# A change to a kernel

A Trainium2 kernel in raw Bass. Each change is traced through the code before it is run; then its result is given, and at the end why.

## The inputs

From the reference program:

~~~python
D_MODEL = 1024
BATCH = 1
SEQ = 1024
DEPTH = 1
DEC_BATCH = 8
DEC_SEQ = 1
PAST_LEN = 4096
PAGE_SIZE = 128
MIX_WIDTH = 2 * D_MODEL
GROUP_WIDTH = MIX_WIDTH // 4
POOL_WINDOWS = (2, 4, 8, 16)
POOL_GC = GROUP_WIDTH // len(POOL_WINDOWS)
POOL_BUF = max(POOL_WINDOWS) - 1
ML_HEADS = 4
ML_DK = GROUP_WIDTH // ML_HEADS
ML_DV = GROUP_WIDTH // ML_HEADS
ML_CHUNK = 128
SB_HEADS = 8
SB_DIM = GROUP_WIDTH // SB_HEADS
SB_BLOCK = 128
N_MEM = 256
MEM_HEADS = 4
MEM_DIM = GROUP_WIDTH // MEM_HEADS
EPS = 1e-6
IN_SPLITS = (GROUP_WIDTH, GROUP_WIDTH,
             GROUP_WIDTH, GROUP_WIDTH, GROUP_WIDTH, ML_HEADS, ML_HEADS, GROUP_WIDTH, GROUP_WIDTH,
             GROUP_WIDTH, GROUP_WIDTH, GROUP_WIDTH, GROUP_WIDTH,
             GROUP_WIDTH, GROUP_WIDTH)
IN_COLS = sum(IN_SPLITS)
SPLIT_POINTS = tuple(int(s) for s in np.cumsum(IN_SPLITS)[:-1])
kernel_name = "hymba_pool_mlstm_stickbreak_memxattn_step"
~~~

The reference program's inputs, by name, type and shape:

~~~text
x_prompt: float32 [1, 1024, 1024]
x_sample: float32 [8, 1, 1024]
mem_prompt: float32 [1, 256, 1024]
state_pool_buf: float32 [1, 8, 15, 512]
state_mlstm_C: float32 [1, 8, 4, 128, 128]
state_mlstm_n: float32 [1, 8, 4, 128]
state_mlstm_m: float32 [1, 8, 4]
cache_sb_k: float32 [1, 320, 128, 8, 64]
cache_sb_v: float32 [1, 320, 128, 8, 64]
cache_mem_k: float32 [1, 8, 256, 4, 128]
cache_mem_v: float32 [1, 8, 256, 4, 128]
page_table: int32 [8, 32]
norm_pre: float32 [1, 1024]
norm_post: float32 [1, 1024]
w_in: float32 [1, 1024, 6664]
pool_w: float32 [1, 4, 128, 128]
pool_scale: float32 [1, 512]
mlstm_gate_bias: float32 [1, 2, 4]
mlstm_norm: float32 [1, 512]
sb_logit_bias: float32 [1, 8]
mem_norm: float32 [1, 1024]
w_mem_kv: float32 [1, 1024, 1024]
w_out: float32 [1, 2048, 1024]
~~~

## The kernel

This version passes the check below. Parts that the changes do not touch are left out, as marked.

~~~python
from contextlib import ExitStack, contextmanager
import concourse.bass as bass
from concourse import mybir
ALU = mybir.AluOpType
ACT = mybir.ActivationFunctionType
AXX = mybir.AxisListType.X
F32 = mybir.dt.float32
F32R = mybir.dt.float32r
I32 = mybir.dt.int32
P = 128
DM = 1024
KT = DM // P
T = 1024
NB = 8
NT = T + NB
CH = NT // 3
GW = 512
GT = GW // P
# ... lines 19 to 21 left out
NPG = PAST // PAGE
SBH, SBD = 8, 64
SCORE_SCALE = SBD ** -0.5
MLH, DK = 4, 128
NMEM = 256
# ... lines 27 to 40 left out
    before = nc.snapshot_sems()
# ... lines 42 to 136 left out
        before = sum(g < j for g in self.gates)
# ... lines 138 to 184 left out
class Shared:
    def __init__(self, ctx, nc, k):
# ... lines 187 to 189 left out
        self.tiles += [("V", 0), ("K", 0), ("Q", 0)]
        for i in range(GT - 1):
            self.tiles += [("K", i + 1), ("G", i), ("Q", i + 1), ("V", i + 1)]
        self.tiles += [("G", GT - 1)]
        self.tile_of = {t: j for j, t in enumerate(self.tiles)}
        self.kT, self.qT, self.vT = sb("kT", [P, 2, NT]), sb("qT", [P, 2, NT]), sb("vT", [P, NT])
        self.page_A = sb("page_A", [P, 1, NPG, SBH])
        self.stream = TileStream(ctx, nc, "c", self.memory, [self.tile_of["G", i] for i in range(GT)], k.xh, k.xl,
                                 k.bank[0:2], k.bank[6:8])
        self.keys = PagedScores(ctx, nc, k, "cp", 0, GT, 4, [k.bank[7]] * GT, self.page_A)
        self.first_columns = {"K": C_K, "Q": C_Q, "V": C_V, "G": C_G}
# ... lines 201 to 209 left out
def first_stage(nc, ctx, k, c):
# ... lines 211 to 221 left out
    x_new, vT, k_tok = sb("x_new", [P, KT, NB]), sb("m_vT", [P, 2, NMEM]), sb("m_k_tok", [P, 2, 2, P])
# ... lines 223 to 242 left out
    with nc.Block() as block:
# ... lines 244 to 273 left out
        def _(act):
# ... lines 275 to 294 left out
            def take_memory(j):
# ... lines 296 to 298 left out
                stream.take(act, j, 0, k.mem_kT[:, h, :] if name == "MK" else vT[:, h % 2, :], ACT.Copy)
# ... lines 300 to 312 left out
            for n, (dst, scale) in enumerate(((c.vT, 1.0), (c.kT[:, 0], 1.0), (c.qT[:, 0], SCORE_SCALE))):
# ... lines 314 to 318 left out
        def _(dve):
# ... lines 320 to 348 left out
            for r in range(NR):
# ... lines 350 to 352 left out
                if r == SAMPLE:
                    dve.wait_ge(lo_done, 2 * r + 2)
                    nc.vector.tensor_tensor(x_new[:], k.xh[:, :, T:NT].bitcast(F32), k.xl[:, :, T:NT].bitcast(F32),
# ... lines 356 to 397 left out
        def _(pe):
            keys.setup_tensor(pe)
            def turn_rows(r):
                n = row_tiles[r][1]
                pe.wait_ge(normed_done, r + 1)
                for q in range(2):
                    if r >= 2:
                        pe.wait_ge(lo_done, 2 * (r - 2) + q + 1)
                    for kk in range(4 * q, 4 * q + 4):
                        last = nc.tensor.transpose(psum[(2 * r + q) % 4][:, kk % 4, 0:n],
                                                   normed[0:n, r % R, kk * P:(kk + 1) * P], k.ident[0:n, 0:n])
                    last.then_inc(turned, 1)
            def turn_memory(h):
# ... lines 411 to 413 left out
                for n, src in enumerate((k.mem_kT[:, h], vT[:, h % 2])):
                    for b in range(2):
                        last = nc.tensor.transpose(m_quad[:, 2 * n + b, :], src[:, b * P:(b + 1) * P], k.ident[:])
# ... lines 417 to 449 left out
def stick_breaking_prompt(nc, ctx, k, c_shared):
    sb = lambda name, shape, dt=F32: ctx.enter_context(nc.sbuf_tensor("c_" + name, shape, dt))
    sem = lambda name: nc.alloc_semaphore("c_" + name)
    kT, qT, vT, page_A, stream, keys = (c_shared.kT, c_shared.qT, c_shared.vT, c_shared.page_A, c_shared.stream,
                                        c_shared.keys)
    tiles, tile_of, M = c_shared.tiles, c_shared.tile_of, c_shared.memory
    bias = keys.bias
    k_tok, v_tok = sb("k_tok", [P, TB, P]), sb("v_tok", [P, TB, P])
    mix = sb("mix", [P, NT])
    new_tok = sb("new_tok", [NB, 2, P])
    minus = sb("minus_bias", [P, SBH])
    W = 512
    KB = W // P
# ... lines 463 to 466 left out
    NU = len(pieces)
    LAST = GT * NU
    HALF = next(u for u, (q, c) in enumerate(pieces) if q == KB)
    wide = lambda q, c: W if c < q // KB else (q % KB + 1) * P
    diagonal = lambda q, c: c == q // KB
    piece = lambda g: (g // NU,) + pieces[g % NU]
    chunk_of = {}
    for i in range(GT):
        for n, t in enumerate((("K", i + 1), ("G", i), ("Q", i + 1), ("V", i + 1))):
            if t in tile_of:
                for c in range(3):
                    chunk_of[i * NU + 3 * n + c] = (t, tile_of[t], c)
# ... lines 479 to 481 left out
    A_turned, AT_ready, weighted = sem("A_turned"), sem("AT_ready"), sem("weighted")
    tok_turned, tok_taken = sem("tok_turned"), sem("tok_taken")
# ... lines 484 to 489 left out
    Z, TURN, Y = k.bank[3:5], (k.bank[5], k.bank[2]), k.bank[6]
    quad = lambda bank: bank[:, :].rearrange("p (b t) -> p b t", b=4)
    REDUCES = (2, 1, 2, 1, 2, 1, 2, 1, 2, 1, 1, 0)
    GROUPS = (4, 5, 6, 7, 8, 9, 10, 11)
    V_TURNED, NEW_TURNED, K_TURNED = 2, 3, 4
    with nc.Block() as block:
        @block.sync
        def _(sp):
            def load_tile(j):
                c_shared.load_tile(sp, k, M + j)
            def load_keys(i, first, end):
                if i < GT:
                    for r in range(first, end):
                        keys.load_keys(sp, i, r)
            def load_query(i):
                if i < GT:
                    keys.load_query(sp, i)
            def load_values(i, first, end):
                for r in range(first, end if i < GT else first):
                    values.load_values(sp, i, r, keys.page_ids)
            load_tile(4)
            load_keys(0, FIRST_KEYS + 4, NP)
            values.setup_sync(sp)
            load_query(1)
            load_keys(1, 0, 4)
            load_values(0, 0, 4)
            for i in range(GT):
                load_keys(i + 1, 4, 6)
                load_tile(4 * i + 5)
                load_keys(i + 1, 6, 9)
                sp.wait_ge(tok_taken, 5 * i + 2)
                sp.sem_inc(sending, 1)
                sp.dma_start(k.sb_v_prompt[:, :, i * P:(i + 1) * P], v_tok[:]).then_inc(v_out, 16)
                load_keys(i + 1, 9, 10)
                load_tile(4 * i + 6)
                load_values(i, 4, 6)
                sp.wait_ge(tok_taken, 5 * i + 3)
                sp.sem_inc(sending, 1)
                sp.dma_start(k.sb_k_sample[:, i * P:(i + 1) * P], new_tok[:, 0]).then_inc(new_out, 16)
                sp.dma_start(k.sb_v_sample[:, i * P:(i + 1) * P], new_tok[:, 1]).then_inc(new_out, 16)
                load_keys(i + 1, 10, 12)
                load_values(i, 6, 8)
                sp.wait_ge(tok_taken, 5 * i + 5)
                sp.sem_inc(sending, 1)
                sp.dma_start(k.sb_k_prompt[:, :, i * P:(i + 1) * P], k_tok[:]).then_inc(k_out, 16)
                load_keys(i + 1, 12, 13)
                load_values(i, 8, 10)
                load_keys(i + 1, 13, 15)
                load_tile(4 * i + 7)
                load_values(i, 10, 12)
                load_keys(i + 1, 15, NP)
                load_values(i, 12, 14)
                load_query(i + 2)
                load_keys(i + 2, 0, 2)
                load_values(i, 14, NP)
                load_tile(4 * i + 8)
                load_keys(i + 2, 2, 4)
                load_values(i + 1, 0, 4)
            sp.wait_ge(v_out, 16 * GT)
            sp.wait_ge(k_out, 16 * GT)
            sp.wait_ge(new_out, 32 * GT)
        @block.scalar
        def _(act):
            def take(t, j, c):
                name, i = t
                columns = slice(c * CH, (c + 1) * CH)
                if name == "V":
                    if c == 0 and i:
                        act.wait_ge(tok_turned, 5 * i - 2)
                    stream.take(act, j, c, vT[:, columns], ACT.Copy)
                if name == "K":
                    if c == 0 and i > 1:
                        act.wait_ge(scored, 2 * NU * (i - 1))
                        act.wait_ge(tok_turned, 5 * (i - 1))
                    stream.take(act, j, c, kT[:, i % 2, columns], ACT.Copy)
                if name == "Q":
                    if c == 0 and i > 1:
                        act.wait_ge(scored, 2 * NU * (i - 1))
                    stream.take(act, j, c, qT[:, i % 2, columns], ACT.Copy, scale=SCORE_SCALE)
                if name == "G":
                    if i and c < 2:
                        act.wait_ge(mix_out[c], 16 * i)
                    if i and c == 2:
# ... lines 573 to 579 stand in the diff
                if n >= RK:
# ... lines 581 to 586 stand in the diff
                                     bias=bias[:, 2 * i + h:2 * i + h + 1]).then_inc(sig_ready, 1)
            def take_turned(n):
                i, q, c = piece(n // 2)
                w = wide(q, c)
                act.wait_ge(A_turned, n + 1)
                if n >= RT:
                    act.wait_ge(weighted, n - RT + 1)
                nc.scalar.activation(AT[:, n % RT, 0:w], TURN[n % 2][:, 0:w], ACT.Copy).then_inc(AT_ready, 1)
            load_tables(nc, act, SIGMOID)
            act.wait_ge(minus_set, 1)
# ... lines 597 to 610 stand in the diff
                    for q in range(2):
                        act.wait_ge(tok_turned, 5 * i + q + 1)
                        nc.scalar.activation(v_tok[:, 4 * q:4 * q + 4, :], quad(TURN[q]), ACT.Copy).then_inc(tok_taken, 1)
                if u == NEW_TURNED and i < GT:
                    act.wait_ge(tok_turned, 5 * i + 3)
                    if i:
                        act.wait_ge(new_out, 32 * i)
                    nc.scalar.activation(new_tok[:].rearrange("p a b -> p (a b)"), TURN[0][0:NB, 0:2 * P], ACT.Copy).then_inc(tok_taken, 1)
                if u == K_TURNED and i < GT:
                    if i:
                        act.wait_ge(k_out, 16 * i)
# ... lines 622 to 627 stand in the diff
                    load_tables(nc, act, LN_EXP)
                    act.wait_ge(values.weighed.sem, values.weighed.at(i, 0))
                    keys.weights(act, i)
                    load_tables(nc, act, SIGMOID)
                if g == 1 or u == NU - 1 and i + 1 < GT:
                    load_tables(nc, act, LN_EXP)
                    keys.softplus_tail(act, 0 if g == 1 else i + 1)
                    load_tables(nc, act, SIGMOID)
        @block.vector
        def _(dve):
            values.setup_vector(dve)
            nc.vector.memset(left[:], 0.0).then_inc(left_set, 1)
            nc.vector.memset(keep[:, :, W:W + 1], 1.0).then_inc(ones_set, 1)
            nc.vector.tensor_scalar(minus[:], bias[:], -1.0, None, ALU.mult).then_inc(minus_set, 1)
            dve.wait_ge(left_set, 1)
            dve.wait_ge(ones_set, 1)
            def products_left(n):
                i, q, c = piece(n // 2)
                w = wide(q, c)
                dve.wait_ge(keep_ready, n + 1)
                if n >= RL:
                    dve.wait_ge(A_ready, n - RL + 1)
                if n >= 2:
                    dve.wait_ge(left_ready, n - 1)
                if diagonal(q, c):
                    nc.vector.tensor_tensor_scan(left[:, n % RL, W - w:W][:, ::-1], keep[:, n % RK, W - w:W][:, ::-1],
                                                 k.ones512[:, 0:w], 1.0, ALU.mult, ALU.min).then_inc(left_ready, 1)
                else:
                    start = W - wide(q, c + 1)
                    nc.vector.tensor_tensor_scan(left[:, n % RL, :][:, ::-1], keep[:, n % RK, :][:, ::-1],
                                                 k.ones512[:, 0:W + 1], left[:, (n - 2) % RL, start:start + 1],
                                                 ALU.mult, ALU.min).then_inc(left_ready, 1)
            def weights(n):
                i, q, c = piece(n // 2)
                w = wide(q, c)
                dve.wait_ge(sig_ready, n + 1)
                dve.wait_ge(left_ready, n + 1)
                nc.vector.tensor_tensor(A[:, n % RA, 0:w], A[:, n % RA, 0:w], left[:, n % RL, W - w + 1:W + 1],
                                        ALU.mult).then_inc(A_ready, 1)
            def gate(i, half):
                dve.wait_ge(weighted, 2 * NU * i + (2 * NU if half else 2 * HALF))
                dve.wait_ge(gated, 3 * i + 3)
                m = mix[:, half * W:(half + 1) * W]
                nc.vector.tensor_tensor(m, Y[:, :], m, ALU.mult).then_inc(y_taken, 1)
            def open_gate(j, c, i):
                dve.wait_ge(gate_open, 3 * i + c + 1)
                m = mix[:, c * CH:(c + 1) * CH]
                nc.vector.tensor_tensor(m, stream.bank(j, c), m, ALU.mult).then_inc(gated, 1)
                if c == 2:
                    dve.wait_ge(gated, 3 * i + 3)
                    nc.vector.tensor_copy(k.new_mix[:, i + 2 * GT, :], mix[:, T:NT]).then_inc(new_kept, 1)
            reduced = [FIRST_KEYS] + [0] * GT
            def reduce_keys(i, count):
                if i < GT:
                    for r in range(reduced[i], reduced[i] + count):
                        keys.reduce_keys(dve, i, r)
                    reduced[i] += count
            for g in range(LAST + 3):
                i, u = g // NU, g % NU
                if u == V_TURNED + 1 and i:
                    gate(i - 1, 1)
                if u == HALF + 3:
                    gate(i, 0)
                if g < LAST:
                    products_left(2 * g)
                    products_left(2 * g + 1)
                    weights(2 * g)
                    weights(2 * g + 1)
                if g in chunk_of and chunk_of[g][0][0] == "G":
                    open_gate(chunk_of[g][1], chunk_of[g][2], i)
                if u % 3 == 0 and M + 4 * i + 4 + u // 3 < len(tiles):
                    stream.split_lo(dve, M + 4 * i + 4 + u // 3)
                if u == 0 and i:
                    values.take_partial(dve, i - 1)
                if u == 1 and i:
                    values.keep(dve, i - 1)
                if u == 2 and i < GT:
                    keys.exponents(dve, i)
                if g == 0:
                    reduce_keys(0, NP - FIRST_KEYS)
                    keys.add_bias(dve, 0)
                if i < GT:
                    reduce_keys(i + 1, REDUCES[u])
                if u == NU - 2 and i + 1 < GT:
                    keys.add_bias(dve, i + 1)
                if g == 1 or u == NU - 1 and i + 1 < GT:
                    keys.softplus(dve, 0 if g == 1 else i + 1)
            gate(GT - 1, 1)
        @block.gpsimd
        def _(pool):
            values.setup_pool(pool)
            def store(i, half):
                pool.wait_ge(y_taken, 2 * i + half + 1)
                pool.sem_inc(storing, 1)
                columns = slice(half * W, (half + 1) * W)
                pool.dma_start(k.mix_dram[i + 2 * GT, :, columns], mix[:, columns]).then_inc(mix_out[half], 16)
            for r in range(FIRST_KEYS, NP):
                keys.multiply_keys(pool, 0, r)
            for i in range(GT):
                for r in range(NP):
                    if r == 5 and i:
                        store(i - 1, 1)
                    if r == 12:
                        store(i, 0)
                    if i + 1 < GT:
                        keys.multiply_keys(pool, i + 1, r)
            store(GT - 1, 1)
            pool.wait_ge(mix_out[0], 16 * GT)
            pool.wait_ge(mix_out[1], 16 * GT)
        @block.tensor
        def _(pe):
            values.setup_tensor(pe)
            def scores(g):
                i, q, c = piece(g)
                w = wide(q, c)
                if g % NU == 0:
                    stream.wait_taken(pe, max(tile_of["K", i], tile_of["Q", i]), 2)
                if g:
                    pe.wait_ge(sig_ready, 2 * g)
                for h in range(2):
                    hs = slice(SBD * h, SBD * (h + 1))
                    last = nc.tensor.matmul(Z[h][:, 0:w], qT[hs, i % 2, q * P:(q + 1) * P],
                                            kT[hs, i % 2, c * W:c * W + w], start=True, stop=not diagonal(q, c))
                    if not diagonal(q, c):
                        last.then_inc(scored, 1)
                if diagonal(q, c):
                    for h in range(2):
# ... lines 755 to 762 stand in the diff
                    if n >= 2:
                        pe.wait_ge(AT_ready, n - 1)
                    for b in range(wide(q, c) // P):
                        last = nc.tensor.transpose(quad(TURN[h])[:, b, :], A[:, n % RA, b * P:(b + 1) * P], k.ident[:])
                    last.then_inc(A_turned, 1)
            def weigh(g):
                i, q, c = piece(g)
                if q == 0 and i:
                    pe.wait_ge(y_taken, 2 * i)
                if q == KB and diagonal(q, c):
                    pe.wait_ge(y_taken, 2 * i + 1)
                pe.wait_ge(tok_taken, 5 * i + 2)
                pe.wait_ge(AT_ready, 2 * g + 2)
                blocks = wide(q, c) // P
                for b in reversed(range(blocks)):
                    for h in range(2):
                        hs = slice(SBD * h, SBD * (h + 1))
                        last = nc.tensor.matmul(Y[hs, (q % KB) * P:(q % KB + 1) * P], v_tok[:, c * KB + b, hs],
                                                AT[:, (2 * g + h) % RT, b * P:(b + 1) * P],
                                                start=diagonal(q, c) and b == blocks - 1, stop=c == 0 and b == 0,
                                                skip_group_check=True)
                        if b == 0:
                            last.then_inc(weighted, 1)
            def turn_tokens(src, tile, taken, g):
# ... lines 787 to 794 stand in the diff
            for g in range(LAST + 3):
                i, u = g // NU, g % NU
                if g < LAST:
                    scores(g)
                if g in chunk_of:
# ... lines 800 to 822 stand in the diff
                    values.weigh(pe, i, 2 * GROUPS.index(u))
def constants(nc, ctx, k):
    sb = lambda name, shape, dt=F32: ctx.enter_context(nc.sbuf_tensor(name, shape, dt))
    k.ident = sb("ident", [P, P])
    k.from_here = sb("from_here", [P, P])
    k.ones = sb("ones", [P, P])
    masked = sb("masked", [P, P])
    k.ident_r, k.masked_r = sb("ident_r", [P, P], F32R), sb("masked_r", [P, P], F32R)
    k.up_to = sb("up_to", [P, P])
    k.ones512 = sb("ones512", [P, 513])
    k.fold = sb("fold", [P, NB])
    k.eps = sb("eps", [P, 1])
    k.within = sb("within", [P, SBH * NPG])
    k.EPS_SET, k.IDENT_SET, k.FOLD_SET = 1, 3, 16
    def fill(pool):
        filled = k.filled
        nc.gpsimd.memset(k.eps[:], EPS).then_inc(filled, 1)
        nc.gpsimd.memset(k.ident[:], 0.0).then_inc(filled, 1)
        pool.wait_ge(filled, 2)
        nc.gpsimd.affine_select(out=k.ident[:], in_=k.ident[:], compare_op=ALU.not_equal, fill=1.0,
                                base=0, pattern=[[-1, P]], channel_multiplier=1).then_inc(filled, 1)
        for tile, value in ((k.from_here, 1.0), (k.ones, 1.0), (masked, 0.0),
                            (k.up_to, 0.0), (k.ones512, 1.0), (k.fold, 0.0)):
            nc.gpsimd.memset(tile[:], value).then_inc(filled, 1)
        pool.wait_ge(filled, 9)
        nc.gpsimd.affine_select(out=k.from_here[:], in_=k.from_here[:], compare_op=ALU.is_ge, fill=0.0,
                                base=0, pattern=[[-1, P]], channel_multiplier=1).then_inc(filled, 1)
        nc.gpsimd.affine_select(out=masked[:], in_=masked[:], compare_op=ALU.is_gt, fill=FAR,
                                base=0, pattern=[[-1, P]], channel_multiplier=1).then_inc(filled, 1)
        nc.gpsimd.affine_select(out=k.up_to[:], in_=k.up_to[:], compare_op=ALU.is_ge, fill=FAR,
                                base=0, pattern=[[1, P]], channel_multiplier=-1).then_inc(filled, 1)
        for g in range(4):
            nc.gpsimd.affine_select(out=k.fold[:], in_=k.fold[:], compare_op=ALU.not_equal, fill=1.0, base=-32 * g,
                                    pattern=[[-1, NB]], channel_multiplier=1).then_inc(filled, 1)
            pool.wait_ge(filled, 13 + g)
        nc.gpsimd.memset(k.within[:], 1.0).then_inc(filled, 1)
        pool.wait_ge(filled, 17)
        nc.gpsimd.memset(k.within[:].rearrange("p (h r) -> p h r", r=NPG)[:, :, 0:1], 0.0).then_inc(filled, 1)
        nc.gpsimd.tensor_copy(k.ident_r[:], k.ident[:]).then_inc(filled, 1)
        nc.gpsimd.tensor_copy(k.masked_r[:], masked[:]).then_inc(filled, 1)
    k.fill = fill
def memory_and_pooling(nc, ctx, k, output_start):
    sb = lambda name, shape, dt=F32: ctx.enter_context(nc.sbuf_tensor("d_" + name, shape, dt))
    S = lambda name, per, unit=1: Signal(ctx, nc, "d_" + name, per, unit)
    sem = lambda name: nc.alloc_semaphore("d_" + name)
    proj = Projection(ctx, nc, "d", 4, 2, k.xh, k.xl, k.bank[0:2])
    UNITS, UB = TB // 2, 2
    UT = UB * P
    PAD = 2 ** MLH
    MB = NMEM // P
    qT = sb("qT", [P, NT])
    kT, v_tok = sb("kT", [P, NMEM]), sb("v_tok", [P, MB, P])
    prob, probT = sb("prob", [P, 2, UB, NMEM]), sb("probT", [P, 2, MB, UT])
    top, total, inv = sb("top", [P, 2, UB]), sb("total", [P, 2, UB]), sb("inv", [P, 2, UB])
    q_diag = probT[:].rearrange("p s m t -> p (s m t)").rearrange("p (b d) -> p b d", b=NB)
    cache = sb("cache", [P, NB, MB, P])
    s_col, new_prob = sb("s_col", [P, MB, NB]), sb("new_prob", [NB, NMEM])
    new_top, new_total, new_inv = sb("new_top", [NB, 1]), sb("new_total", [NB, 1]), sb("new_inv", [NB, 1])
    new_probT = sb("new_probT", [P, MB, NB])
    u = sb("u", [P, PAD + NT])
    sums = [sb("sums0", [P, PAD + T]), sb("sums1", [P, PAD + T])]
    pooled = sums[0]
    mix_d, mix_a = sb("mix_d", [P, NT]), sb("mix_a", [P, NT])
    pooled_new = sb("pooled_new", [P, NB])
    buf_rows = sb("buf_rows", [NB * POOL_BUF, P])
    new_sums = [sb(f"new_sums{n}", [P, NB, PAD]) for n in range(2)]
    edge = sb("edge", [P, PAD])
    inv_count, adds = sb("inv_count", [P, MLH, PAD]), sb("adds", [P, MLH, MLH])
    inv_count_g, adds_g = sb("inv_count_g", [P, PAD]), sb("adds_g", [P, MLH])
    scale_all, scale = sb("scale_all", [P, MLH]), sb("scale", [P, 1])
    pool_w = sb("pool_w", [P, P])
    out_rows = sb("out_rows", [POOL_BUF + NB, P])
    NO = POOL_BUF + NB
    quad = lambda bank: bank[:, :].rearrange("p (b t) -> p b t", b=4)
    pair = lambda bank: bank[:, :].rearrange("p (b t) -> p b t", b=2)
    B3, B4, B5, B6, B7 = k.bank[3:8]
    SC, TP = (B3, B4), (B5, B6)
    page_ids, ids_in = sb("page_ids", [1, NB * NPG], I32), sem("ids_in")
    paged = PagedValues(ctx, nc, k, "dp", GT, NB - GT, 4, k.bank[2], k.page_A)
    WEIGHED_BEFORE = {(0, 2): 0, (1, 0): 1, (1, 1): 2, (2, 0): 3, (2, 1): 4, (2, 2): 5, (3, 1): 6, (3, 2): 7}
# ... lines 903 to 916 left out
    with nc.Block() as block:
# ... lines 918 to 1025 left out
        def _(dve):
# ... lines 1027 to 1033 left out
            for i in range(MLH):
# ... lines 1035 to 1049 left out
                def take_turned(n):
                    dve.wait_ge(turned.sem, turned.at(i, n + 1))
                    dve.wait_ge(weighted.sem, weighted.at(i, n - 1))
                    nc.vector.tensor_copy(probT[:, n % 2], pair(TP[n % 2])).then_inc(turned_taken.sem, 1)
# ... lines 1054 to 1061 left out
                nc.vector.tensor_copy(kT[:], k.mem_kT[:, bass.ds(i, 1), :].rearrange("p a t -> p (a t)")).then_inc(small_set.sem, 1)
# ... lines 1063 to 1069 left out
                for b in range(NB):
                    last = nc.vector.tensor_scalar(q_diag[:, b, :], k.ident[:], qT[:, T + b:T + b + 1], None, ALU.mult)
# ... lines 1072 to 1090 left out
                take_turned(0)
                take_turned(1)
# ... lines 1093 to 1106 left out
                nc.vector.tensor_copy(new_sums[0][:, :, POOL_BUF:PAD],
                                      u[:, PAD + T:PAD + NT].rearrange("p (b o) -> p b o", o=1)).then_inc(buf_taken.sem, 1)
# ... lines 1109 to 1111 left out
                take_turned(2)
                take_turned(3)
# ... lines 1114 to 1133 left out
                nc.vector.scalar_tensor_tensor(out=pooled_new[:], in0=new_sums[0][:, :, PAD - 1], scalar=whole,
                                               in1=u[:, PAD + T:PAD + NT], op0=ALU.mult, op1=ALU.subtract)\
# ... lines 1136 to 1141 left out
                nc.vector.tensor_tensor(new_mix(3), B4[:, 0:NB], mix_d[:, T:NT], ALU.mult).then_inc(new_gated.sem, 1)
                dve.wait_ge(proj.taken.sem, proj.taken.at(i, 12))
                for c, (bank, a, b) in enumerate(((B5, 0, 512), (B6, 512, T), (B3, T, NT))):
# ... lines 1145 to 1151 left out
        def _(pe):
# ... lines 1153 to 1156 left out
            def pages(i, j, c):
                if (j, c) == (0, 1) and i:
                    paged.gather(pe, i - 1)
                if (j, c) in WEIGHED_BEFORE:
                    paged.weigh(pe, i, 2 * WEIGHED_BEFORE[j, c])
            for i in range(MLH):
                def score(n):
                    pe.wait_ge(exp_done.sem, exp_done.at(i, n - 1))
                    for b in range(UB):
                        t0 = (UB * n + b) * P
                        last = nc.tensor.matmul(pair(SC[n % 2])[:, b, :], qT[:, t0:t0 + P], kT[:], start=True, stop=True)
                    last.then_inc(scored.sem, 1)
                def turn(n):
                    pe.wait_ge(prob_ready.sem, prob_ready.at(i, n + 1))
                    pe.wait_ge(turned_taken.sem, turned_taken.at(i, n - 1))
                    for m in range(MB):
                        for b in range(UB):
                            last = nc.tensor.transpose(pair(TP[n % 2])[:, m, b * P:(b + 1) * P],
                                                       prob[:, n % 2, b, m * P:(m + 1) * P], k.ident[:])
                    last.then_inc(turned.sem, 1)
                def weigh(n):
                    pe.wait_ge(turned_taken.sem, turned_taken.at(i, n + 1))
                    if n % 2 == 0:
                        pe.wait_ge(y_taken.sem, y_taken.at(i, n // 2))
                    for m in range(MB):
                        last = nc.tensor.matmul(pair(B7)[:, n % 2, :], v_tok[:, m, :], probT[:, n % 2, m, :],
                                                start=(m == 0), stop=(m == MB - 1))
                    last.then_inc(weighted.sem, 1)
# ... lines 1185 to 1199 left out
                for m in range(MB):
                    last = nc.tensor.transpose(B7[0:NB, m * P:(m + 1) * P], s_col[:, m, :], k.ident[:])
# ... lines 1202 to 1211 left out
                nc.tensor.transpose(B3[:, 0:NB * POOL_BUF], buf_rows[:], k.ident[0:NB * POOL_BUF, 0:NB * POOL_BUF])\
# ... lines 1213 to 1215 left out
                nc.tensor.transpose(B3[0:NO, P:2 * P], u[:, PAD + T - POOL_BUF:PAD + NT], k.ident[:]).then_inc(u_turned.sem, 1)
                for m in range(MB):
                    last = nc.tensor.transpose(B3[:, 256 + m * NB:256 + (m + 1) * NB], new_prob[:, m * P:(m + 1) * P],
                                               k.ident[0:NB, 0:NB])
                last.then_inc(new_back.sem, 1)
                weigh(0)
                weigh(1)
                proj.multiply(pe, i, 3, before=pages)
                weigh(2)
                weigh(3)
# ... lines 1226 to 1238 left out
def mlstm_gates(nc, ctx, k):
# ... lines 1240 to 1244 left out
    gates, biased, gate_bias = sb("gates", [P, NT]), sb("biased", [G, NT]), sb("gate_bias", [G, 1])
# ... lines 1246 to 1264 left out
    with nc.Block() as block:
        @block.sync
        def _(sp):
# ... lines 1268 to 1273 left out
            sp.dma_start(k.new_gates_dram, biased[:, T:NT]).then_inc(to_dram, 16)
# ... lines 1275 to 1364 left out
        def _(pe):
# ... lines 1366 to 1368 left out
            nc.tensor.transpose(tiny[0:1, 0:R], ends[:, 0:1], k.ident[0:R, 0:R])
            nc.tensor.transpose(tiny[0:1, R:2 * R], ends[:, 1:2], k.ident[0:R, 0:R]).then_inc(turned, 1)
            pe.wait_ge(dve_row, 11)
            nc.tensor.transpose(tiny[0:R, 3 * R:3 * R + 1], m_prev_row[:], k.ident[0:1, 0:1]).then_inc(turned, 1)
            pe.wait_ge(turned, 3)
            nc.tensor.transpose(k.bank[4][:, 0:R], a[:], k.ident[0:R, 0:R])
            nc.tensor.transpose(k.bank[4][:, P:P + R], n_rows[:], k.ident[0:R, 0:R]).then_inc(turned, 1)
def mlstm(nc, ctx, k):
    sb = lambda name, shape, dt=F32: ctx.enter_context(nc.sbuf_tensor("b_" + name, shape, dt))
    S = lambda name, per, unit=1: Signal(ctx, nc, "b_" + name, per, unit)
# ... lines 1379 to 1383 left out
    kT, vT, qT, sig = (sb(n, [P, NT]) for n in ("kT", "vT", "qT", "sig"))
# ... lines 1385 to 1387 left out
    W = sb("W", [P, TB, P])
# ... lines 1389 to 1397 left out
    mix = sb("mix", [P, NT])
    h, sq, ln, rstd = sb("h", [P, NT]), sb("sq", [P, NT]), sb("ln", [P, NT]), sb("rstd", [P, NT])
# ... lines 1400 to 1415 left out
    turned, tok_taken = S("turned", 4), S("tok_taken", 4)
# ... lines 1417 to 1425 left out
    with nc.Block() as block:
# ... lines 1427 to 1467 left out
        def _(act):
# ... lines 1469 to 1479 left out
            def reciprocal_root(i):
# ... lines 1481 to 1483 left out
                nc.scalar.activation(ln[:, T:NT], TINY[:, 2 * NB:3 * NB], ACT.Ln, scale=1.0 / P,
# ... lines 1485 to 1491 left out
            for i in range(MLH):
                final = i == MLH - 1
                act.wait_ge(k_new_ready.sem, k_new_ready.at(i, 0))
                for c in range(3):
                    take(i, K_, c, kT, ACT.Copy, DK ** -0.5)
# ... lines 1497 to 1500 left out
                for c in range(3):
                    take(i, V_, c, vT, ACT.Copy)
# ... lines 1503 to 1540 left out
        def _(dve):
            for s in (proj.lo_ready, w_arg, tok_taken, W_sum, W_arg, SW_ready, C_ready, qw_ready, diag_ready,
# ... lines 1543 to 1556 left out
            def mixed_rows(i):
# ... lines 1558 to 1564 left out
                nc.vector.tensor_copy(k.new_mix[:, i + GT, :], mix[:, T:NT]).then_inc(new_kept.sem, 1)
# ... lines 1566 to 1570 left out
            for i in range(MLH):
# ... lines 1572 to 1593 left out
                for q in range(2):
                    dve.wait_ge(turned.sem, turned.at(i, q + 1))
                    w = w_col[:, 4 * q:4 * q + 4].rearrange("p (c o) -> p c o", o=1).to_broadcast([P, 4, P])
                    nc.vector.tensor_tensor(kw_tok[:, 4 * q:4 * q + 4, :], quad(halves[q]), w,
                                            ALU.mult).then_inc(tok_taken.sem, 1)
                dve.wait_ge(proj.taken.sem, proj.taken.at(0, 3 * tile(i, V_) + 3))
                nc.vector.tensor_tensor(v_diag[:], k.ident[:].rearrange("p (o t) -> p o t", o=1).to_broadcast([P, NB, P]),
                                        vT[:, T:NT].rearrange("p (b o) -> p b o", o=1).to_broadcast([P, NB, P]),
                                        ALU.mult).then_inc(diag_ready.sem, 1)
                for q in range(2):
                    dve.wait_ge(turned.sem, turned.at(i, q + 3))
                    nc.vector.tensor_copy(v_tok[:, 4 * q:4 * q + 4, 0:P], quad(halves[q])).then_inc(tok_taken.sem, 1)
                split(i, O_)
                nc.vector.tensor_tensor(k_new[:], kT[:, T:NT], new_row(i, 0), ALU.mult).then_inc(k_new_ready.sem, 1)
# ... lines 1608 to 1632 left out
                nc.vector.tensor_tensor(qn[:], n_new[:, 0:NB], qT[:, T:NT], ALU.mult).then_inc(n_new_ready.sem, 1)
                dve.wait_ge(C_in.sem, C_in.at(i, 1))
                wide = new_row(i, 1).rearrange("p (b o) -> p b o", o=1).to_broadcast([P, NB, P])
                nc.vector.tensor_tensor(C_old[:], C_old[:], wide, ALU.mult).then_inc(carried.sem, 1)
# ... lines 1637 to 1658 left out
                for n, first, end in groups:
                    both = NUM[n][:, 0:(end - first) * (P + 1)].rearrange("p (c v) -> p c v", v=P + 1)
                    wide = inv[:, 1, first:end].rearrange("p (c o) -> p c o", o=1).to_broadcast([P, end - first, P])
                    nc.vector.tensor_tensor(h_tok[:, first:end, :], both[:, :, 0:P], wide, ALU.mult).then_inc(h_tok_ready.sem, 1)
# ... lines 1663 to 1671 left out
                nc.vector.tensor_tensor(h[:, T:NT], TINY[:, 0:NB], new_inv[:, 1, :], ALU.mult).then_inc(h_new.sem, 1)
                dve.wait_ge(h_new.sem, h_new.at(i, 1))
                dve.wait_ge(proj.taken.sem, proj.taken.at(0, 3 * tile(i, O_) + 3))
                nc.vector.tensor_tensor(h[:, T:NT], h[:, T:NT], sig[:, T:NT], ALU.mult).then_inc(h_ready.sem, 1)
# ... lines 1676 to 1713 left out
        def _(pe):
# ... lines 1715 to 1717 left out
            nc.tensor.transpose(HI[:, 0:MLH * TB], k.e_rows[:], k.ident[0:MLH * TB, 0:MLH * TB]).then_inc(e_turned, 1)
            def multiply(i, n, hooks={}):
                proj.multiply(pe, 0, tile(i, n), before=lambda _, j, c: hooks[c]() if c in hooks else None)
            for i in range(MLH):
                def turn(src, q, done):
                    if done:
                        pe.wait_ge(tok_taken.sem, tok_taken.at(i, q + 1))
                    elif i == 0:
                        pe.wait_ge(e_kept, 1)
                    for b in range(4):
                        last = nc.tensor.transpose(quad(halves[q])[:, b, :], src[:, (4 * q + b) * P:(4 * q + b + 1) * P],
                                                   k.ident[:])
                    last.then_inc(turned.sem, 1)
                def turn_values():
                    pe.wait_ge(proj.taken.sem, proj.taken.at(0, 3 * tile(i, V_) + 3))
                    for q in range(2):
                        turn(vT, q, True)
# ... lines 1735 to 1741 left out
                def turn_back():
                    pe.wait_ge(h_tok_ready.sem, h_tok_ready.at(i, 3))
                    for q in range(2):
                        for b in range(4):
                            last = nc.tensor.transpose(quad(back[q])[:, b, :], h_tok[:, 4 * q + b, :], k.ident[:])
                        last.then_inc(h_turned.sem, 1)
                def sum_squares():
# ... lines 1749 to 1751 left out
                    nc.tensor.matmul(TINY[:, 2 * NB:3 * NB], k.ones[:], sq[:, T:NT], start=True,
# ... lines 1753 to 1762 left out
                for q in range(2):
                    turn(kT, q, False)
                multiply(i, Q_, {1: turn_values})
                pe.wait_ge(tok_taken.sem, tok_taken.at(i, 4))
# ... lines 1767 to 1773 left out
                for c in range(TB):
                    last = nc.tensor.matmul(quad(halves[c // 4])[:, c % 4, :], kT[:, c * P:(c + 1) * P],
# ... lines 1776 to 1793 left out
                nc.tensor.transpose(N_TURN[0:NB + 1, :], n_new[:], k.ident[:]).then_inc(n_turned.sem, 1)
                multiply(i, G_, {1: turn_back, 2: sum_squares})
class PagedScores:
    PAIRS = NPG // 2
    def __init__(self, ctx, nc, k, tag, first, count, ring, sums, weights):
        sb = lambda name, shape, dt=F32: ctx.enter_context(nc.sbuf_tensor(f"{tag}_{name}", shape, dt))
        S = lambda name, per, unit=1: Signal(ctx, nc, f"{tag}_{name}", per, unit)
# ... lines 1801 to 1855 left out
    def add_bias(self, dve, i):
# ... lines 1857 to 1859 left out
        wide = self.bias[:].rearrange("p (h o) -> p h o", o=1).to_broadcast([P, SBH, NPG])
        self.nc.vector.tensor_tensor(self.z[:, i % 2], self.z[:, i % 2], wide, ALU.add).then_inc(self.biased.sem, 1)
# ... lines 1862 to 1897 left out
class PagedValues:
    PAIRS = NPG // 2
    def __init__(self, ctx, nc, k, tag, first, count, ring, partial, weights):
        sb = lambda name, shape, dt=F32: ctx.enter_context(nc.sbuf_tensor(f"{tag}_{name}", shape, dt))
        S = lambda name, per, unit=1: Signal(ctx, nc, f"{tag}_{name}", per, unit)
# ... lines 1903 to 1910 left out
        self.gather_done, self.kept = S("gather_done", 1), S("y_kept", 1)
# ... lines 1912 to 1927 left out
    def setup_vector(self, dve):
        for s in (self.rows_taken, self.kept):
# ... lines 1930 to 1944 left out
    def weigh(self, pe, i, r):
        if r == 0:
            pe.wait_ge(self.kept.sem, self.kept.at(i, 0))
        for t in (r, r + 1):
            s = t % self.ring
            pe.wait_ge(self.V_in[s].sem, self.V_in[s].at(i, 2 * (t // self.ring + 1)))
        for t in (r, r + 1):
            for e in range(2):
                p = 2 * t + e
                g = 32 * (p % 4)
                last = self.nc.tensor.matmul(self.PARTIAL[g:g + SBH, :], self.A[:, i % self.A.shape[1], p, :],
                                             self.values[:, t % self.ring, e, :], start=(p < 4), stop=(p >= NPG - 4),
                                             skip_group_check=True)
            last.then_inc(self.weighed.sem, 1)
# ... lines 1959 to 1970 left out
    def keep(self, dve, i):
        dve.wait_ge(self.gather_done.sem, self.gather_done.at(i, 1))
        self.nc.vector.tensor_copy(self.k.y_new[:, :, i + self.first],
                                   self.PARTIAL[:, 0:GT]).then_inc(self.kept.sem, 1)
# ... lines 1975 to 1993 left out
def output(nc, ctx, k, begun):
# ... lines 1995 to 2025 left out
    with nc.Block() as block:
# ... lines 2027 to 2209 left out
        def _(pe):
# ... lines 2211 to 2216 left out
            def piece(b, c):
                for e in range(WC):
                    for h in range(2):
                        product(b, WC * ORDER[c] + e, h, c == 0 and e == 0, c == NW - 1 and e == WC - 1)
# ... lines 2221 to 2232 left out
            for c in range(NW):
# ... lines 2234 to 2242 left out
                piece(0, c)
                if c == LAG + 1:
                    mix_ready(1)
                    piece(1, 0)
                if c > LAG:
                    piece(1, c - LAG)
            for c in range(NW - LAG, NW):
                piece(1, c)
# ... lines 2251 to 2253 left out
            for b in range(2, TB):
# ... lines 2255 to 2257 left out
                if b < TB - 1:
                    for c in range(NW):
                        piece(b, c)
# ... lines 2261 to 2312 left out
def build(nc, ins, outs):
    k = Operands(nc, ins, outs)
    with ExitStack() as ctx:
        sb = lambda name, shape, dt=F32: ctx.enter_context(nc.sbuf_tensor(name, shape, dt))
        k.bank = [ctx.enter_context(nc.psum_tensor(f"bank{n}", [P, 512], F32)) for n in range(8)]
# ... lines 2318 to 2323 left out
        k.xh, k.xl = (normed.enter_context(nc.sbuf_tensor(name, [P, KT, NT], F32R)) for name in ("xh", "xl"))
# ... lines 2325 to 2331 left out
        k.page_A = normed.enter_context(nc.sbuf_tensor("page_A", [P, NB - GT, NPG, SBH], F32))
# ... lines 2333 to 2359 left out
~~~

## The check

Each version is built for the chip and then run in the instruction-level simulator with its race detector on. The run must end, and the outputs must be finite and agree with the reference within bounds. A version can fail by a data race, a semaphore race, a deadlock, NaN or inf, wrong values, a read of memory that it has not written, or a refusal by the build. The simulator fills memory that was never written with NaN and refuses most reads of bytes that still belong to an earlier tile.

## Change 1, to the kernel above

~~~diff
--- before.py
+++ after.py
@@ -573,7 +573,7 @@
                         act.wait_ge(new_kept, i)
                     act.wait_ge(stream.projected, stream.made(j) + c + 1)
                     nc.scalar.activation(mix[:, columns], stream.bank(j, c), ACT.Sigmoid).then_inc(gate_open, 1)
-            def sigmoids(n):
+            def kept(n):
                 i, q, c = piece(n // 2)
                 h, w = n % 2, wide(q, c)
                 act.wait_ge(scored, n + 1)
@@ -581,6 +581,9 @@
                     act.wait_ge(left_ready, n - RK + 1)
                 nc.scalar.activation(keep[:, n % RK, W - w:W], Z[h][:, 0:w], ACT.Sigmoid, scale=-1.0,
                                      bias=minus[:, 2 * i + h:2 * i + h + 1]).then_inc(keep_ready, 1)
+            def stopped(n):
+                i, q, c = piece(n // 2)
+                h, w = n % 2, wide(q, c)
                 if n >= RA:
                     act.wait_ge(A_turned, n - RA + 1)
                 nc.scalar.activation(A[:, n % RA, 0:w], Z[h][:, 0:w], ACT.Sigmoid,
@@ -597,14 +600,14 @@
             act.wait_ge(ones_set, 1)
             for g in range(LAST + 3):
                 i, u = g // NU, g % NU
+                tokens = i < GT and u in (V_TURNED, NEW_TURNED, K_TURNED)
                 if g < LAST:
-                    sigmoids(2 * g)
-                    sigmoids(2 * g + 1)
+                    for n in (2 * g, 2 * g + 1):
+                        kept(n)
+                        if not tokens:
+                            stopped(n)
                 if g in chunk_of:
                     take(*chunk_of[g])
-                if 2 <= g < LAST + 2:
-                    take_turned(2 * g - 4)
-                    take_turned(2 * g - 3)
                 if u == V_TURNED and i < GT:
                     if i:
                         act.wait_ge(v_out, 16 * i)
@@ -622,6 +625,12 @@
                     for q in range(2):
                         act.wait_ge(tok_turned, 5 * i + q + 4)
                         nc.scalar.activation(k_tok[:, 4 * q:4 * q + 4, :], quad(TURN[q]), ACT.Copy).then_inc(tok_taken, 1)
+                if tokens:
+                    stopped(2 * g)
+                    stopped(2 * g + 1)
+                if 2 <= g < LAST + 2:
+                    take_turned(2 * g - 4)
+                    take_turned(2 * g - 3)
                 if u % 3 == 0 and M + 4 * i + 4 + u // 3 < len(tiles):
                     stream.split_hi(act, M + 4 * i + 4 + u // 3)
                 if u == 3 and i < GT:
@@ -755,8 +764,7 @@
                         nc.tensor.matmul(Z[h][:, w - P:w], k.ident_r[:], k.masked_r[:], start=False, stop=True).then_inc(scored, 1)
             def turn_weights(g):
                 i, q, c = piece(g)
-                pe.wait_ge(tok_taken, 5 * i + (5 if g % NU + 2 > K_TURNED else 3 if g % NU + 2 > NEW_TURNED
-                                               else 2 if g % NU + 2 > V_TURNED else 0))
+                pe.wait_ge(tok_taken, 5 * i + (5 if g % NU + 2 >= K_TURNED else 3 if g % NU + 2 >= NEW_TURNED else 2))
                 for h in range(2):
                     n = 2 * g + h
                     pe.wait_ge(A_ready, n + 1)
@@ -787,8 +795,8 @@
                 stream.wait_taken(pe, tile, 2)
                 pe.wait_ge(tok_taken, taken)
                 for q in range(2):
-                    if g >= 2:
-                        pe.wait_ge(AT_ready, 2 * (g - 2) + q + 1)
+                    if g >= 3:
+                        pe.wait_ge(AT_ready, 2 * (g - 3) + q + 1)
                     for b in range(4):
                         last = nc.tensor.transpose(quad(TURN[q])[:, b, :], src[:, (4 * q + b) * P:(4 * q + b + 1) * P], k.ident[:])
                     last.then_inc(tok_turned, 1)
@@ -800,23 +808,25 @@
                     stream.chunk(pe, *chunk_of[g][1:])
                 if u == 1 and i:
                     values.gather(pe, i - 1)
+                if i < GT and u == NEW_TURNED:
+                    pe.wait_ge(tok_taken, 5 * i + 2)
+                    pe.wait_ge(AT_ready, 2 * (g - 3) + 1)
+                    nc.tensor.transpose(TURN[0][0:NB, 0:P], kT[:, i % 2, T:NT], k.ident[:])
+                    nc.tensor.transpose(TURN[0][0:NB, P:2 * P], vT[:, T:NT], k.ident[:]).then_inc(tok_turned, 1)
+                if i < GT and u == K_TURNED:
+                    turn_tokens(kT[:, i % 2, :], tile_of["K", i], 5 * i + 3, g)
+                if g >= 3 and u == V_TURNED:
+                    weigh(g - 3)
+                if i < GT and u == V_TURNED:
+                    turn_tokens(vT, tile_of["V", i], 5 * i, g)
                 if u == 2 and i < GT:
                     if i:
                         pe.wait_ge(values.kept.sem, values.kept.at(i, 0))
                     keys.sum_pages(pe, i)
                 if 2 <= g < LAST + 2:
                     turn_weights(g - 2)
-                if g >= 3:
+                if g >= 3 and u != V_TURNED:
                     weigh(g - 3)
-                if i < GT and u == V_TURNED:
-                    turn_tokens(vT, tile_of["V", i], 5 * i, g)
-                if i < GT and u == NEW_TURNED:
-                    pe.wait_ge(tok_taken, 5 * i + 2)
-                    pe.wait_ge(AT_ready, 2 * (g - 2) + 1)
-                    nc.tensor.transpose(TURN[0][0:NB, 0:P], kT[:, i % 2, T:NT], k.ident[:])
-                    nc.tensor.transpose(TURN[0][0:NB, P:2 * P], vT[:, T:NT], k.ident[:]).then_inc(tok_turned, 1)
-                if i < GT and u == K_TURNED:
-                    turn_tokens(kT[:, i % 2, :], tile_of["K", i], 5 * i + 3, g)
                 if i < GT and u in GROUPS:
                     if u == GROUPS[0]:
                         pe.wait_ge(keys.A_ready.sem, keys.A_ready.at(i, 1))
~~~

### Trace

1. Hunks in order.
   - `sigmoids` splits into `kept` (reads `Z`, `minus`; writes `keep`; increments `keep_ready`) and `stopped` (waits `A_turned`; writes `A`; increments `sig_ready`).
   - ACT loop: `tokens` holds at u = 2, 3, 4 with i < GT. There both `stopped` calls move behind the chunk and token copies. `take_turned` moves behind the token copies on every trip.
   - `turn_weights`: the `tok_taken` threshold changes from `>` to `>=`, with floor 2 in place of 0.
   - `turn_tokens`: the `AT_ready` wait goes from g-2 to g-3.
   - PE loop: NEW, K and V token transposes move ahead of `turn_weights(g - 2)`; `weigh(g - 3)` precedes the V transposes at u = 2; NEW's `AT_ready` wait also goes to g-3.

2. `TURN` (banks 5 and 2): does a token transpose overwrite weights that ACT still has to read? At trip g the last weights in `TURN[q]` come from `turn_weights(g-3)`, issued on trip g-1, with n = 2(g-3)+q. `take_turned(n)` increments `AT_ready` to n+1 = 2(g-3)+q+1, which is exactly the new wait. At g = 14 (i = 1, V) the waits are 23 and 24, for n = 22 and 23. At g = 15 NEW touches only `TURN[0]` and waits for 25, n = 24. At g = 2 no weights have been turned, so skipping the wait is right; the guard `g >= 3` matches. The old g-2 threshold would now refer to weights not yet turned.

3. The other direction: can weights overwrite tokens that ACT has not copied? `turn_weights` on trip g takes g-2, so u' + 2 = u. For u' = 0 the wait is 5i+2, both V copies. For u' = 1 it is 5i+3, the NEW copy. For u' = 2 it is 5i+5, both K copies. Later u' keep 5i+5. For g-2 = 10, read on trip 12, the wait is 5, the i = 0 total. Successive tokens are guarded too: NEW waits `tok_taken` 5i+2, and K waits 5i+3. Weights over older weights keep `AT_ready` n-1. Every reuse of both banks has its wait.

4. Does `tok_turned` still count in the order expected? PE issues V at u = 2 (5i+1, 5i+2), NEW at u = 3 (5i+3), K at u = 4 (5i+4, 5i+5). ACT waits for those same numbers. `tok_taken` is raised by ACT alone, in the same order, and SP's waits 5i+2, 5i+3, 5i+5 are unaffected. One incrementing engine each leaves no ambiguous increment here.

5. `v_tok`: ACT overwrites it at u = 2 of group i while group i-1's last `weigh` reads it. On trip 14 that is `weigh(11)`. The new code places it before `turn_tokens(vT, ...)`, so the `tok_turned` that ACT waits for follows those matmuls. The Trainium skill's TensorE page says matmuls start and complete in program order, and the transposes are matmuls; the copy is therefore ordered behind the reads. `weigh(11)` itself waits `AT_ready` 24, supplied on ACT trip 13, and `tok_taken` 2. The pair of conditions `u == V_TURNED` and `u != V_TURNED` runs it once per trip; trip LAST+2 has u = 2 and is served by the first.

6. Is there a cycle at g = 2? PE: `scores(2)` waits `sig_ready` 4 (ACT trip 1), then chunk 2, then V transposes, then `turn_weights(0)` waiting `tok_taken` 2. ACT: `kept(4)`, `kept(5)`, chunk 2, V copies raising `tok_taken` to 2, then `stopped(4)`, `stopped(5)`, then `take_turned(0)`. `kept` waits only `scored` and `left_ready`; DVE issues `products_left` before `weights`, so even a ring of 2 needs just the previous trip's scans. ACT reaches the token copies without `A_turned`. After that `turn_weights(0)` proceeds with `A_ready` 1 and 2 from trip 0. RA stands in omitted lines; the last `stopped` needs 2g+2-RA, and PE can supply 2g-2 on that trip, as it did for the old calls. At trip 2 no cycle arises.

7. Trip 15 (i = 1, u = 3): PE does `scores(15)`, the G chunk, NEW (`tok_taken` 7, `AT_ready` 25), `turn_weights(13)` (`tok_taken` 8), `weigh(12)`, which waits `y_taken` 2. DVE's `gate(0, 1)` opens its trip 15 and needs `weighted` 24, reached by `weigh(11)` on PE trip 14. ACT copies NEW after its G chunk and then runs `stopped(30)`. Each party waits on earlier work.

8. Trip 16 (u = 4) is the riskiest for a stall: ACT now holds `stopped` behind the G chunk c = 1, whose `take` waits `mix_out[1]` 16i, so DVE's `weights` on this trip stands still meanwhile. Does pool's store need that DVE work? `store(i-1, 1)` stands at r == 5 and needs `y_taken` 2i from `gate(i-1, 1)` at DVE u = 3, before the blocked point. The multiplications r = 0 to 4 precede it; REDUCES gives 2+1+2+1 = 6 reductions through u = 3, so their slots turn over without trip 16. In fact the sixth reduction needs r = 5, already behind the store. The cycle does not form.
   `k_out` 16i comes from the previous group's SP send. K transposes wait `tok_taken` 5i+3 from ACT trip 15.

9. `Z`, `keep` and `A` with the split: `scores(g+1)` waits `sig_ready` 2g+2, so both `stopped` calls are complete; ACT is strict FIFO and both `kept` reads precede them. `weights` waits `sig_ready` and `left_ready` per n, and `sig_ready` still rises in order of n. `A` slots keep their `A_turned` wait.

10. `take_turned` later on ACT: `take_turned(2g-3)` needs `weighted` 2g-2-RT. PE reaches 2g-4 through `weigh(g-3)`, whose `AT_ready` 2g-4 came from ACT trip g-1. `turn_weights(g-2)` needs at most `AT_ready` 2g-4 as well. The last trips, g = LAST and LAST+1, have `tokens` False and run as ordinary ones.

11. Remaining dependencies: `sum_pages` stays ahead of `turn_weights`, and waits `values.kept`, done at DVE u = 1. V of the next tile at u = 9 waits `tok_turned` 5i+3. K two tiles on waits the full preceding count. `split_hi` for the G tile of groups 0 to 2 runs at u = 0, three trips ahead of its chunk, and for the last group's G tile earlier still. No new operand or memory appears.

12. Forecast: the version is expected to pass. The riskiest new access is the token transposes into `TURN` before this trip's weights, closed by `act`-supplied `AT_ready` at `2 * (g - 3) + q + 1` one way and the raised `tok_taken` thresholds the other. Residual doubt lies in the omitted ring sizes.

Verdict before the run: it passes the check (chance of passing: 90 in 100).

### Result

The version passed the check. It also gave the right result on a Trainium2 chip.

## Why change 1 passed

A near version deadlocked:

~~~text
DeadlockException: Deadlock detected!
simulate(): machine quiescent with 11 timeline(s) still parked — deadlock:
  Core 0: ACT waits for PE, PE waits for ACT.
  Core 0: ACT is stuck at I-5700 (Activation, kernel.py:586): c_A_turned (Sem136) is 0 and must be >= 1. PE I-7850 (Matmult, kernel.py:765) would add 1, but comes 1 instruction after I-7849, where PE is stuck; 95 more instructions would add to it.
  Core 0: PE is stuck at I-7849 (EventSemaphore, just before kernel.py:765): c_tok_taken (Sem140) is 0 and must be >= 2. ACT I-5709 (Activation, kernel.py:610) would add 1, but comes 5 instructions after I-5700, where ACT is stuck; 19 more instructions would add to it.
[cut]
~~~

From that version to this one (the hunks that bear on the fault; 2 others are left out):

~~~diff
--- before.py
+++ after.py
@@ -574,5 +574,5 @@
                     act.wait_ge(stream.projected, stream.made(j) + c + 1)
                     nc.scalar.activation(mix[:, columns], stream.bank(j, c), ACT.Sigmoid).then_inc(gate_open, 1)
-            def sigmoids(n):
+            def kept(n):
                 i, q, c = piece(n // 2)
                 h, w = n % 2, wide(q, c)
@@ -582,4 +582,7 @@
                 nc.scalar.activation(keep[:, n % RK, W - w:W], Z[h][:, 0:w], ACT.Sigmoid, scale=-1.0,
                                      bias=minus[:, 2 * i + h:2 * i + h + 1]).then_inc(keep_ready, 1)
+            def stopped(n):
+                i, q, c = piece(n // 2)
+                h, w = n % 2, wide(q, c)
                 if n >= RA:
                     act.wait_ge(A_turned, n - RA + 1)
@@ -598,7 +601,10 @@
             for g in range(LAST + 3):
                 i, u = g // NU, g % NU
+                tokens = i < GT and u in (V_TURNED, NEW_TURNED, K_TURNED)
                 if g < LAST:
-                    sigmoids(2 * g)
-                    sigmoids(2 * g + 1)
+                    for n in (2 * g, 2 * g + 1):
+                        kept(n)
+                        if not tokens:
+                            stopped(n)
                 if g in chunk_of:
                     take(*chunk_of[g])
@@ -620,4 +626,7 @@
                         act.wait_ge(tok_turned, 5 * i + q + 4)
                         nc.scalar.activation(k_tok[:, 4 * q:4 * q + 4, :], quad(TURN[q]), ACT.Copy).then_inc(tok_taken, 1)
+                if tokens:
+                    stopped(2 * g)
+                    stopped(2 * g + 1)
                 if 2 <= g < LAST + 2:
                     take_turned(2 * g - 4)
~~~

The easiest break is the cycle at g = 2 (u = `V_TURNED`). PE now runs the V transposes and then `turn_weights(0)`, which waits `tok_taken` 2, so it needs both ACT V copies first.

The near version kept both sigmoids together in `sigmoids`, ahead of those copies. Its message fits: ACT stood at the `A` activation waiting for `c_A_turned` 1, so n = RA, likely 4 on trip 2 (RA is not printed). PE stood before the transpose that would give that 1, waiting for `c_tok_taken` 2. The copy that would raise it came five instructions after the stuck activation.

The split breaks this. `kept(4)` and `kept(5)` wait only for `scored` and `left_ready`; under `if tokens:` the `stopped` calls, which hold `act.wait_ge(A_turned, n - RA + 1)`, follow the copies. ACT thus raises `tok_taken` to 2 without any weight turned. In the starting kernel `turn_weights(0)` waited for `tok_taken` 0, so the old order was safe.

Data stay ordered by `AT_ready` at `2 * (g - 3) + q + 1` before tokens overwrite `TURN`, and by the `>=` thresholds 5i+2, 5i+3 and 5i+5 before weights overwrite tokens. The deciding rule comes from code and message: an in-order queue must not wait for a count whose producer needs a later instruction of that queue.

The trace in hindsight. The forecast was right. Step 6 decided it: it placed `turn_weights(0)` behind `tok_taken` 2 and showed that ACT reaches the V copies without `A_turned`, the very pair in the message. Steps 2 and 3 closed the bank reuse with thresholds that recount correctly. Steps 6 and 10 leaned on ring sizes RA, RK and RT that are left out; the pass settles the doubt about them in the simulator, and the chip gave the right result.

To carry over. When token transposes and copies are moved ahead of weight transposes that share banks, list for each engine the waits standing before the copy that frees the bank, and check at the first trip that none needs a transpose queued behind that copy.
